# A change to a kernel

A Trainium2 kernel in raw Bass. Each change is traced through the code before it is run; then its result is given, and at the end why.

## The inputs

From the reference program:

~~~python
D_MODEL = 1024
BATCH = 1
SEQ = 512
DEPTH = 1
DEC_BATCH = 8
DEC_SEQ = 8
PAST_LEN = 1024
PAGE_SIZE = 128
C_CONV = 512
CONV_K = 31
N_HEADS = 8
N_KV = 2
HEAD_DIM = 64
HPG = N_HEADS // N_KV
CMP_BLOCK = 32
CMP_STRIDE = 16
CMP_RATIO = CMP_BLOCK // CMP_STRIDE
SEL_BLOCK = 64
N_SEL = 16
WINDOW = 512
Q_BLOCK = 128
ROPE_THETA = 10000.0
FORCE_BONUS = 1000.0
NEG_INF = -1e30
N_GROUPS = 4
EXP_PER_GROUP = 8
N_EXPERTS = N_GROUPS * EXP_PER_GROUP
TOP_K_IN_GROUP = 2
D_EXPERT = 128
EPS = 1e-6
KV_W = N_KV * HEAD_DIM
IN_SPLITS = (2 * C_CONV, N_HEADS * HEAD_DIM, KV_W, KV_W, KV_W, KV_W, KV_W, KV_W, 3 * N_HEADS, 2 * D_MODEL)
IN_COLS = sum(IN_SPLITS)
kernel_name = 'hybrid_conformer_nsa_hmoe_step'
~~~

The reference program's inputs, by name, type and shape:

~~~text
x_prompt: float32 [1, 512, 1024]
x_sample: float32 [8, 8, 1024]
cache_k_cmp: float32 [1, 80, 128, 2, 64]
cache_v_cmp: float32 [1, 80, 128, 2, 64]
cache_k_sel: float32 [1, 80, 128, 2, 64]
cache_v_sel: float32 [1, 80, 128, 2, 64]
state_k_win: float32 [1, 8, 512, 2, 64]
state_v_win: float32 [1, 8, 512, 2, 64]
state_conv: float32 [1, 8, 30, 512]
page_table: int32 [8, 8]
g_mix: float32 [1, 1024]
w_in: float32 [1, 1024, 4376]
w_dw: float32 [1, 31, 512]
b_dw: float32 [1, 512]
conv_norm_g: float32 [1, 512]
conv_norm_b: float32 [1, 512]
w_conv_out: float32 [1, 512, 1024]
w_ck1: float32 [1, 32, 64, 64]
b_ck1: float32 [1, 64]
w_ck2: float32 [1, 64, 64]
w_cv1: float32 [1, 32, 64, 64]
b_cv1: float32 [1, 64]
w_cv2: float32 [1, 64, 64]
w_nsa_out: float32 [1, 512, 1024]
w_o: float32 [1, 1024, 1024]
g_ffn: float32 [1, 1024]
w_rg: float32 [1, 1024, 4]
b_rg: float32 [1, 4]
w_re: float32 [1, 1024, 32]
b_re: float32 [1, 32]
w_gate: float32 [1, 32, 1024, 128]
w_up: float32 [1, 32, 1024, 128]
w_down: float32 [1, 32, 128, 1024]
g_final: float32 [1024]
~~~

## The kernel

This version passes the check below. Parts that the changes do not touch are left out, as marked.

~~~python
from contextlib import ExitStack
import numpy as np
import concourse.bass as bass
from concourse import mybir
F32 = mybir.dt.float32
BF16 = mybir.dt.bfloat16
I32 = mybir.dt.int32
U16 = mybir.dt.uint16
U32 = mybir.dt.uint32
ALU = mybir.AluOpType
ACT = mybir.ActivationFunctionType
AX = mybir.AxisListType
P = 128
D = 1024
KD = D // P
# ... lines 16 to 83 left out
J_OUT = len(ORDER)
LATE = [("wo", 0), ("wo", 1), ("n2", 0), ("wo", 2), ("lg", 0), ("n2", 1), ("wo", 3), ("lg", 1), ("n2", 2), ("wo", 4), ("lg", 2), ("n2", 3),
        ("lg", 3), ("n2", 4), ("lg", 4)]
JOB.update({name: J_OUT + 2 * KD + n for n, name in enumerate(LATE)})
J_POS = J_OUT + 2 * KD + len(LATE)
J_INV = J_POS + 1
J_MOE = J_INV + 1
# ... lines 91 to 99 left out
def build(nc, a):
    o = a["outs"]
    with ExitStack() as ctx:
# ... lines 103 to 106 left out
        ps = ctx.enter_context(nc.psum_tensor("ps", [P, SLOTS, 1024], F32))
        def slot(j):
            return ps[:, home_of(j)[0], :]
# ... lines 110 to 121 left out
        def claim(pe, j, it=None, per=0, after=()):
            wants = [want(x, it, per, 1) for x in after]
            if home_of(j)[1]:
                wants.append(want(j, it, per, 0))
            highest(pe, emptied, wants)
# ... lines 127 to 165 left out
        ident = sb("ident", [P, P])
# ... lines 167 to 332 left out
        s_dve = sem("s_dve")
# ... lines 334 to 448 left out
        firsts, at = [(ident[:, :], a["c_ident"])], 0
# ... lines 450 to 485 left out
        def _(sp):
# ... lines 487 to 623 left out
            def freed(x, what):
                take(sp, J_MOE + 4 * ((x - HOMES_W) // 2) + what)
# ... lines 626 to 658 left out
            with sp.If(more < NE):
                for x in range(2 * NUSUAL, 2 * NPAIR):
                    _, e = over(x)
# ... lines 662 to 711 left out
        def _(pool):
# ... lines 713 to 863 left out
            def rows_out(p):
                result_of(pool, J_MOE + 4 * p + 2, J_MOE + 4 * p + 3)
                pool.indirect_dma_start(a["yscratch"][0:2 * T, :], bass.IndirectOffsetOnAxis(ap=slots_of[:, 1, blocks_of(p):blocks_of(p) + 1], axis=0), ye[p % 2], None,
                                        bounds_check=2 * T - 1, oob_is_err=False).then_inc(s_ye[p % 2], 16)
            def rows_of(p0, p1):
                for p in range(p0, min(p0 + 4, p1)):
                    if p >= 4:
                        take(pool, J_MOE + 4 * (p - 4))
                    rows_in(p)
                for p in range(p0, p1):
                    if p + 4 < p1:
                        take(pool, J_MOE + 4 * p)
# ... lines 876 to 883 left out
        def _(act):
# ... lines 885 to 1096 left out
            def activate(p):
                j = J_MOE + 4 * p
# ... lines 1099 to 1102 left out
            def results(p):
                j = J_MOE + 4 * p
# ... lines 1105 to 1133 left out
        def _(dve):
# ... lines 1135 to 1550 left out
            take(dve, J_POS)
            at, total = slot(J_POS)[:, 0:NT * NE], slot(J_POS)[:, 512:512 + NE]
# ... lines 1553 to 1557 left out
            give(V.tensor_tensor(at_place, jump, at, ALU.add), J_POS)
            result_of(dve, J_POS)
# ... lines 1560 to 1569 left out
            take(dve, J_INV)
            st.do(V.tensor_scalar(found[:, 0, :], slot(J_INV)[:, 0:NPAIR], 64.0, None, ALU.mult))
            give(V.tensor_tensor(found[:, 1, :], found[:, 0, :], slot(J_INV)[:, NPAIR:2 * NPAIR], ALU.add), J_INV)
            result_of(dve, J_INV)
# ... lines 1574 to 1598 left out
            def put_rows(p):
                j = J_MOE + 4 * p
# ... lines 1601 to 1603 left out
            def gate_up(p):
                j, s = J_MOE + 4 * p, p % 2
# ... lines 1606 to 1643 left out
        def _(pe):
            mm = nc.tensor.matmul
            tr = nc.tensor.transpose
            def project(j, weights, x, n_k):
                claim(pe, j)
# ... lines 1649 to 1654 left out
            fill(tr(slot(j)[:, 0:N_VEC], vec_rows[:, :], ident[0:N_VEC, 0:N_VEC]), j)
            def row_turned(i):
                j, n = JOB["norm", i], TS[i]
                pe.wait_ge(s_xs, i + 1)
                claim(pe, j)
                for k in range(KD):
                    last = tr(slot(j)[:, k * P:k * P + n], xs[0:n, i, k * P:(k + 1) * P], ident[0:n, 0:n])
                fill(last, j)
            def keys_values(i):
                j = JOB["kv", i]
                result_of(pe, JOB["norm", i])
                claim(pe, j)
# ... lines 1667 to 1690 left out
            claim(pe, j)
            for c in range(CC):
                for half in range(2):
                    at = (c // 2) * 512 + (c % 2) * 240 + half * 120
                    last = tr(slot(j)[:, at:at + 120], cst[0:120, half, c * P:(c + 1) * P], ident[0:120, 0:120])
            fill(last, j)
            j = JOB["wdw"]
            claim(pe, j)
            for c in range(CC):
                last = tr(slot(j)[:, c * TAPS:(c + 1) * TAPS], wdr[:, c * P:(c + 1) * P], ident[0:TAPS, 0:TAPS])
# ... lines 1701 to 1705 left out
            def keys_turned(s):
                j = JOB["kt", s]
                claim(pe, j)
                pe.wait_ge(s_rope, NT)
                for i in range(NT):
                    last = tr(slot(j)[:, i * P:i * P + TS[i]], rot[on(h, i), i, s, :], ident[on(h, i), on(h, i)])
                fill(last, j)
            def raw_turned(n, *us):
                for u in us:
# ... lines 1715 to 1718 left out
                    claim(pe, j)
                    for k in range(KD):
                        last = tr(slot(j)[:, k * P:(k + 1) * P], raw[r % 2][:, (u % 2) * KD + k, :], ident[:, :])
                    fill(last, j)
            def own_turned(n):
# ... lines 1724 to 1726 left out
                claim(pe, j)
                for k in range(16):
                    last = tr(slot(j)[:, k * STR_P:(k + 1) * STR_P], src[0:STR_P, k, :], ident[0:STR_P, 0:STR_P])
                fill(last, j)
            def compress_first(n):
# ... lines 1732 to 1734 left out
                claim(pe, j)
# ... lines 1736 to 1740 left out
                claim(pe, j)
# ... lines 1742 to 1748 left out
            def rotated(c):
                j = JOB["rope", c]
                result_of(pe, JOB["q", c])
                claim(pe, j)
# ... lines 1753 to 1773 left out
            claim(pe, j)
            for c in range(CC):
                result_of(pe, JOB["ga", c])
            for c in range(CC):
                tr(slot(j)[0:PAD, c * P:(c + 1) * P], aP[:, c, SEQ:SEQ + PAD], ident[:, :])
                last = tr(slot(j)[0:NS_TOK, C + c * P:C + (c + 1) * P], anew[:, c, :], ident[:, :])
# ... lines 1780 to 1788 left out
            claim(pe, j)
# ... lines 1790 to 1806 left out
            claim(pe, j)
# ... lines 1808 to 1812 left out
            claim(pe, j)
# ... lines 1814 to 1827 left out
            def merge_gates(*ns):
                for n in ns:
                    j = JOB["mg", n]
                    claim(pe, j)
# ... lines 1832 to 1846 left out
            def turns(u):
                x = unit[u]
                for g in range(NKV):
# ... lines 1850 to 1852 left out
                    for n in range(x.n_br * x.nb):
                        last = tr(turned[g][:, n * P:(n + 1) * P], x.prob[:, g, n * P:(n + 1) * P], ident[:, :])
# ... lines 1855 to 1876 left out
            def cmp_turns(c):
                pe.wait_ge(s_cnorm, c + 1)
                for qt in range(QT):
                    last = tr(cbank[0:2 * STR_P, qt * P:(qt + 1) * P], Pc[c % 2][:, qt * NKV:(qt + 1) * NKV, :].rearrange("p g k -> p (g k)"), ident[:, :])
# ... lines 1881 to 1906 left out
            def keys(pair, *ns):
                for n in ns:
                    j = JOB["keys", pair, n]
                    pe.wait_ge(*((s_kin[n], 32 * (pair + 1)) if n < 2 else (s_kw, 32 * (pair + 1))))
                    claim(pe, j)
                    for p in range(NPG):
                        src = kraw[n][:, p, :] if n < 2 else kwraw[:, p // WB, p % WB, :]
                        last = tr(slot(j)[:, p * P:(p + 1) * P], src, ident[:, :])
                    fill(last, j)
            def over_channels(j, x):
                claim(pe, j)
# ... lines 1918 to 1921 left out
            def small_scores(pair):
# ... lines 1923 to 1925 left out
                claim(pe, j)
# ... lines 1927 to 1937 left out
            def cmp_turned(pair):
                j = JOB["pcn", pair]
                pe.wait_ge(s_pcn, pair + 1)
                claim(pe, j)
                fill(tr(slot(j)[:, 0:P], pcn, ident[:, :]), j)
            def importance(pair):
                j = JOB["imp", pair]
                result_of(pe, JOB["pcn", pair])
                claim(pe, j)
                fill(mm(slot(j)[:, 0:NSELB], pcT[0:NCS, :], ovl[0:NCS, :], start=True, stop=True), j)
            def over_heads(pair):
                j = JOB["head", pair]
                result_of(pe, JOB["imp", pair])
                claim(pe, j)
                fill(mm(slot(j)[:, 0:NSELB], hsum[:, :], imp[pair % 2][:, 0, :], start=True, stop=True), j)
            def outputs_turned(pair):
                j = JOB["turn", pair]
                result_of(pe, JOB["out", pair])
                claim(pe, j)
                fill(tr(slot(j)[:, 0:P], osb, ident[:, :]), j)
            def sample_pair(pair):
# ... lines 1959 to 1961 left out
                claim(pe, j)
# ... lines 1963 to 1974 left out
                claim(pe, j)
                for n in range(8):
                    last = tr(slot(j)[:, n * P:(n + 1) * P], x[:, n * P:(n + 1) * P], ident[:, :])
                fill(last, j)
                j = JOB["pt2", pair]
                claim(pe, j)
                for n in range(4):
                    tr(slot(j)[:, n * P:(n + 1) * P], x[:, (8 + n) * P:(9 + n) * P], ident[:, :])
                for n in range(2):
                    tr(slot(j)[0:DS, 512 + n * P:512 + (n + 1) * P], x[:, CMP0 - 2 * DS + n * DS:CMP0 - DS + n * DS], ident[:, :])
                fill(tr(slot(j)[0:NCS, 768:896], x[:, CMP0:PW], ident[:, :]), j)
# ... lines 1986 to 1990 left out
                for b in range(2):
                    pe.wait_ge(s_vin[b], 32 * (pair + 1))
                j = JOB["out", pair]
                claim(pe, j)
                rows_b = [slice(b * 64, b * 64 + 64) for b in range(2)]
                O = [slot(j)[r, 0:P] for r in rows_b]
                for n in range(8):
                    if n == 4:
                        result_of(pe, JOB["pt", pair])
                    for b in range(2):
                        mm(O[b], PTs[:, n, rows_b[b]], vsel[b][:, n, :], start=n == 0, stop=False, skip_group_check=True)
                result_of(pe, JOB["pt2", pair])
                for n in range(WB):
                    for b in range(2):
                        mm(O[b], PTs[:, 8 + n, rows_b[b]], vwin[:, b, n, :], start=False, stop=False, skip_group_check=True)
                for n in range(2):
                    for b in range(2):
                        mm(O[b], PTn[0:DS, n, rows_b[b]], vst[0:DS, b, n, :], start=False, stop=False, skip_group_check=True)
                for b in range(2):
                    last = mm(O[b], PTn[0:NCS, 2, rows_b[b]], vst[0:NCS, b, 2, :], start=False, stop=True, skip_group_check=True)
                fill(last, j)
                if more:
                    importance(pair + 1)
                    over_heads(pair + 1)
            keys(0, 0, 1)
            merge_gates(0, 1, 2, 3)
            conv_done(pe)
            over_channels(JOB["mean"], cv)
            merge_gates(4, 5, 6, 7)
            keys(0, 2)
            merge_gates(8, 9)
            pe.wait_ge(s_sqd, CC)
            over_channels(JOB["var"], sq)
            merge_gates(*range(10, 22))
            small_scores(0)
            merge_gates(22, 23)
            cmp_turned(0)
            merge_gates(24)
            importance(0)
            merge_gates(25)
            over_heads(0)
            merge_gates(26)
            for pair in range(PAIRS):
                sample_pair(pair)
            outputs_turned(PAIRS - 1)
            pe.wait_ge(s_silc, CC)
            pe.wait_ge(s_wout, 16 * (1 + 2 * HPG))
            result_of(pe, J_OUT - 2, J_OUT - 1)
            pe.wait_ge(s_oT, HPG)
            for m in range(KD):
                mc = slice(m * P, (m + 1) * P)
                project(J_OUT + 2 * m, lambda k: wco[:, k, mc], cv, CC)
                project(J_OUT + 2 * m + 1, lambda k: wno[k][:, mc], oT, HPG)
            pe.wait_ge(s_wo, 16)
            pe.wait_ge(s_merged, KD)
            def merged_out(i):
                j = JOB["wo", i]
                claim(pe, j)
                if i < QT:
                    for lo in (0, 512):
                        for k in range(KD):
                            last = mm(slot(j)[:, lo:lo + 512], xT[:, k, i * P:(i + 1) * P], wo[:, k, lo:lo + 512], start=k == 0, stop=k == KD - 1)
                else:
                    for k in range(KD):
                        for b in range(2):
                            last = mm(slot(j)[b * NS_TOK:(b + 1) * NS_TOK, b * 512:(b + 1) * 512], xT[:, k, SEQ:T], wo[:, k, b * 512:(b + 1) * 512],
                                      start=k == 0, stop=k == KD - 1)
                fill(last, j)
            def normed_turned(i):
                j, n = JOB["n2", i], TS[i]
                pe.wait_ge(s_xs, NT + i + 1)
                claim(pe, j)
                for k in range(KD):
                    last = tr(slot(j)[:, k * P:k * P + n], xs2[0:n, i, k * P:(k + 1) * P], ident[0:n, 0:n])
                fill(last, j)
            def logits(i):
                j, n = JOB["lg", i], TS[i]
                result_of(pe, JOB["n2", i])
                pe.wait_ge(s_wr, 16 * 6)
                claim(pe, j)
                for k in range(KD):
                    last = mm(slot(j)[0:n, 0:NR], xT[:, k, i * P:i * P + n], wr[:, k, :], start=k == 0, stop=k == KD - 1)
                fill(last, j)
            merged_out(0)
            merged_out(1)
            normed_turned(0)
            for i in range(2, NT):
                merged_out(i)
                logits(i - 2)
                normed_turned(i - 1)
# ... lines 2081 to 2096 stand in the diff
                    last = mm(slot(J_INV)[half * BR:(half + 1) * BR, 0:2 * NPAIR].rearrange("p (c a) -> p c a", c=2), in_row[r, x, :],
                              codes[r, x, :, :].rearrange("p c (a b) -> p c a b", b=2)[:, :, :, half], start=x == 0, stop=x == 2 * NT - 1)
            fill(last, J_INV)
            def turn(p):
                j = J_MOE + 4 * p
                pe.wait_ge(s_xe[p % 4], 16 * (p // 4 + 1))
                claim(pe, j)
                for k in range(KD):
                    last = tr(slot(j)[:, k * P:(k + 1) * P], xe[p % 4].rearrange("c (p k) -> c p k", k=KD)[:, :, k], ident[:, :])
                fill(last, j)
            def gates_ups(p):
                j = J_MOE + 4 * p
                claim(pe, j + 1, after=(j,))
                for x in (2 * p, 2 * p + 1):
                    pe.wait_ge(s_we[x % HOMES_W], 32 * (x // HOMES_W + 1))
                for k in range(KD):
                    for u in range(2):
                        last = mm(slot(j + 1)[u * BR:(u + 1) * BR, 0:2 * F], xeT[p % 2][:, k, u * BR:(u + 1) * BR], wgu[(2 * p + u) % HOMES_W][:, :, k, :],
                                  start=k == 0, stop=k == KD - 1)
                fill(last, j + 1)
            def hidden(p):
                pe.wait_ge(s_hid, p + 1)
                tr(slot(J_MOE + 4 * p + 1)[:, 512:512 + P], hid[p % 2], ident[:, :]).then_inc(s_hidT, 1)
            def downs(p):
                j = J_MOE + 4 * p
                for half in range(2):
                    claim(pe, j + 2 + half, after=(j + 1,) if half == 0 else ())
                    if half == 0:
                        for x in (2 * p, 2 * p + 1):
                            pe.wait_ge(s_wd[x % HOMES_W], 16 * (x // HOMES_W + 1))
                    for u in range(2):
# ... lines 2128 to 2133 stand in the diff
                for p in range(p0, p1):
                    gates_ups(p)
                    if p > p0:
                        downs(p - 1)
                    hidden(p)
                    if p + 2 < p1:
                        turn(p + 2)
                downs(p1 - 1)
            experts(0, NUSUAL)
            pe.wait_ge(s_eid, 2)
            more = more_blocks(pe)
            with pe.If(more < NE):
                experts(NUSUAL, NPAIR)
WEIGHTS = ("x_prompt x_sample cache_k_cmp cache_v_cmp cache_k_sel cache_v_sel state_k_win state_v_win state_conv page_table g_mix "
           "w_in w_dw b_dw conv_norm_g conv_norm_b w_conv_out w_ck1 b_ck1 w_ck2 w_cv1 b_cv1 w_cv2 w_nsa_out w_o g_ffn w_rg b_rg "
           "w_re b_re w_gate w_up w_down g_final").split()
KVP, KVS = (1, 1, SEQ, NKV, HD), (1, DB, DS, NKV, HD)
OUTS = [("y_prompt", (1, SEQ, D)), ("y_sample", (DB, DS, D)),
        ("k_cmp_p", KVP), ("v_cmp_p", KVP), ("k_sel_p", KVP), ("v_sel_p", KVP), ("k_win_p", KVP), ("v_win_p", KVP), ("conv_p", (1, 1, PAD, C)),
        ("k_cmp_s", KVS), ("v_cmp_s", KVS), ("k_sel_s", KVS), ("v_sel_s", KVS),
        ("k_win_s", (1, DB, WIN, NKV, HD)), ("v_win_s", (1, DB, WIN, NKV, HD)), ("conv_s", (1, DB, PAD, C))]
def constants():
    f = np.float32
    def bf16(x):
        return (np.ascontiguousarray(x, f).view(np.uint32) >> 16).astype(np.uint16)
    pos = np.concatenate([np.arange(SEQ), np.tile(PAST + np.arange(DS), DB)]).astype(f)
    inv = (f(10000.0) ** (-np.arange(HD // 2, dtype=f) * f(2.0) / f(HD))).astype(f)
    ang = (pos[:, None] * inv[None, :]).astype(f)
    cos, sin = np.cos(ang).astype(f), np.sin(ang).astype(f)
    def by_row(x):
        full = np.zeros((NT * P, 32), f)
        full[:T] = x
        return np.ascontiguousarray(full.reshape(NT, P, 32).transpose(1, 0, 2))
    q = np.arange(P)
    t = np.arange(SEQ)
    n = np.arange(32)
    cmask = np.where(n[None, :] * 16 + 31 <= t[:, None], 0.0, NEG).reshape(QT, P, 32).transpose(1, 0, 2)
    row_t = q % DS
    j8 = np.arange(DS)
    rmask = np.stack([np.where(j8[None, :] <= row_t[:, None], NEG, 0.0), np.where(j8[None, :] <= row_t[:, None], 0.0, NEG)], 1)
    perm = np.zeros((P, P), f)
    for b in range(P):
        e = b % HD
        if e < 32:
            perm[b + 32, b] = -1.0
        else:
            perm[b - 32, b] = 1.0
    seq, g, tt = q // 64, q % 64 // 32, q % DS
    hs = ((seq[:, None] == seq) & (g[:, None] == g) & (tt[:, None] == tt)).astype(f)
    i, j = np.arange(HD)[:, None], np.arange(NSELB)[None, :]
    ov = ((i * 16 < (j + 1) * SELB) & (i * 16 + 32 > j * SELB)).astype(f)
    bonus = np.zeros((P, NSELB), f)
    bonus[:, [0, NSELB - 2, NSELB - 1]] = 1000.0
    return {
        "c_ident": np.eye(P, dtype=f), "c_identb": bf16(np.eye(P)),
        "c_causal": bf16(np.where(q[None, :] <= q[:, None], 0.0, NEG)), "c_cmask": bf16(cmask),
        "c_rmask": bf16(rmask), "c_perm": perm, "c_hsum": hs, "c_ovl": ov,
        "c_jidx": np.tile(np.arange(1, NSELB + 1, dtype=f), (P, 1)), "c_bonus": bonus,
        "c_anyok": (q >= 31).astype(f)[:, None], "c_ones": np.full((P, P), 1.0 / C, f), "c_pmod": np.stack([q % 8, q % 32, q < HD, q >= HD], 1).astype(f), "c_mhalf": np.full((P, 8), -0.5, f),
        "c_cosT": np.ascontiguousarray(np.tile(cos.T, (4, 1))), "c_sinT": np.ascontiguousarray(np.tile(sin.T, (4, 1))),
        "c_cosR": by_row(cos), "c_sinR": by_row(sin),
        "c_idx": np.concatenate([np.arange(NG, 0, -1), np.arange(EPG, 0, -1), BR * np.arange(NE),
                                 np.arange(N_OVER), BR * np.arange(1, MAX_OVER + 1)]).astype(f)[None, :],
        "c_tri": np.where(q[:, None] < q[None, :], 1.0 / C, 0.0).astype(f), "c_zero": np.zeros((1, D), f),
    }
def kernel(**inputs):
    import concourse.bacc as bacc
    from concourse.bass_utils import run_bass_kernel_spmd
    nc = bacc.Bacc("TRN2", target_bir_lowering=False, num_devices=1)
    arrays, args = {}, {}
    for name, x in list((n, np.ascontiguousarray(inputs[n])) for n in WEIGHTS) + list(constants().items()):
        arrays[name] = x
        args[name] = nc.dram_tensor(name, x.shape, mybir.dt.from_np(x.dtype), kind="ExternalInput").ap()
    for name in ("xscratch", "yscratch"):
        args[name] = nc.dram_tensor(name, (NBLK * BR, D), F32).ap()
    args["gscratch"] = nc.dram_tensor("gscratch", (NS_TOK, 3 * NH), F32).ap()
    args["outs"] = {name: nc.dram_tensor("out_" + name, shape, F32, kind="ExternalOutput").ap() for name, shape in OUTS}
    build(nc, args)
    r = run_bass_kernel_spmd(nc, [arrays], core_ids=[0])
    return tuple(r.results[0]["out_" + name] for name, _ in OUTS)
~~~

## The check

Each version is built for the chip and then run in the instruction-level simulator with its race detector on. The run must end, and the outputs must be finite and agree with the reference within bounds. A version can fail by a data race, a semaphore race, a deadlock, NaN or inf, wrong values, a read of memory that it has not written, or a refusal by the build. The simulator fills memory that was never written with NaN and refuses most reads of bytes that still belong to an earlier tile.

## Change 1, to the kernel above

~~~diff
--- before.py
+++ after.py
@@ -2081,16 +2081,20 @@
             logits(3)
             normed_turned(4)
             logits(4)
+            def busy(j, n):
+                claim(pe, j)
+                for _ in range(n):
+                    tr(slot(j)[:, 0:P], ident[:, :], ident[:, :])
+            busy(J_POS, 16)
             pe.wait_ge(s_chosen, QT)
-            claim(pe, J_POS)
             at = slot(J_POS)
             mm(at[:, 0:NT * NE], ones_b, so_far[:, 0:NT * NE], start=True, stop=False, skip_group_check=True)
             mm(at[:, 0:QT * NE], tri_b, chosen[:, 0:QT * NE], start=False, stop=True, skip_group_check=True)
             pe.wait_ge(s_chosen, NT)
             mm(at[:, QT * NE:NT * NE], tri_b[0:NS_TOK, :], chosen[0:NS_TOK, QT * NE:], start=False, stop=True, skip_group_check=True)
             fill(mm(at[:, 512:512 + NE], ones_b, so_far[:, NT * NE:], start=True, stop=True), J_POS)
+            busy(J_INV, 36)
             pe.wait_ge(s_onehot, 3)
-            claim(pe, J_INV)
             for x in range(2 * NT):
                 r = on(h, x % NT)
                 for half in range(2):
@@ -2128,6 +2132,7 @@
                         last = mm(slot(j + 2 + half)[u * BR:(u + 1) * BR, 0:512], hidT[p % 2][:, u * BR:(u + 1) * BR],
                                   wdn[(2 * p + u) % HOMES_W][:, half * 512:(half + 1) * 512], start=True, stop=True)
                     fill(last, j + 2 + half)
+            busy(J_MOE, 52)
             def experts(p0, p1):
                 for p in (p0, p0 + 1):
                     turn(p)
~~~

### Trace

1. Hunks in order.
 - Hunk 1a defines `busy(j, n)`: one `claim(pe, j)`, then n transposes of `ident` into `slot(j)[:, 0:P]`, columns 0..127 of the slot's first bank, with no increment.
 - Hunk 1b: `busy(J_POS, 16)` goes before `pe.wait_ge(s_chosen, QT)`, and the old `claim(pe, J_POS)` goes away.
 - Hunk 1c: `busy(J_INV, 36)` goes before `pe.wait_ge(s_onehot, 3)`, and the old `claim(pe, J_INV)` goes away.
 - Hunk 2: `busy(J_MOE, 52)` precedes `def experts`; `turn(0)` still claims `J_MOE`.

2. Is the new instruction legal? Output is F32 PSUM (`ps` is F32) of 128 x 128; both inputs are `ident`, allocated as `sb("ident", [P, P])`. The form `tr(slot(j)[:, 0:P], osb, ident[:, :])` has the same output and identity. One output is 128 fp32, 512 bytes, inside one 2 KiB bank. `ident` is filled from `a["c_ident"]`, and PE has already used it in `normed_turned(4)`, just above, so it is loaded. The loop name `_` is local to `busy`, so the engine function's name is untouched.

3. Does a removed claim leave a slot unguarded? `busy` begins with `claim(pe, j)`, so the claims of `J_POS` and `J_INV` are still issued, before the first write rather than after the semaphore wait. The previous tenant's readers are covered by `wants.append(want(j, it, per, 0))` and `highest(pe, emptied, wants)`. The bodies of `want`, `highest` and `home_of` are left out; their arguments here are the same as before.

4. The dropped shelter of `s_chosen`: could that wait alone have ordered an earlier reader of the slot? The transposes now land before `s_chosen` reaches QT. The protocol ties a slot's reuse to its tenants' `give`, for example `give(V.tensor_tensor(at_place, jump, at, ALU.add), J_POS)` on the last of the DVE reads. The claim names the tenant directly, so the shelter is not needed as far as the lines show. The same holds for `s_onehot` and, at `J_MOE`, for `s_xe[0]`.

5. Can the earlier claim deadlock? A claim waits for a tenant with a lower job number. Before `busy(J_POS)` PE has issued everything through `logits(4)`; before `busy(J_INV)` the `J_POS` fill too; before `busy(J_MOE)` the `J_INV` fill. Previously PE also needed both waits before its first write, so swapping their order adds no work that another engine awaits. No cycle appears.

6. Do the dummy values survive in `J_POS`? Trips 0, 8 and 15 all write columns 0..127 with identity. Then `mm(at[:, 0:NT * NE], ..., start=True` writes columns 0..159 on 128 partitions: NT is 5 (QT 4 plus the sample tile) and NE is 32. The Trainium skill's PSUM page says a `first_mm` matmul clears the bank's bits in the written quadrants and overwrites its outputs. All dummy columns are overwritten; the following `start=False` matmuls add onto the fresh sums. Column 512 lies in the second bank and has its own `start=True`.

7. `J_INV`: 36 transposes fill columns 0..127 on all partitions. At x=0, half 0 writes rows 0..BR with `start=x == 0`, then half 1 the other rows, also with start. With two halves covering 128 rows, BR is 64: each half is two whole quadrants, so neither start clears the other's bits. x=1, a middle trip, adds; x=9, the last, stops. DVE reads only columns 0..2*NPAIR, all written. Any identity columns beyond are not read.

8. `J_MOE`: after 52 transposes, `turn(0)` waits `s_xe[0]` for 16, claims again and writes k=0..7, covering columns 0..1023. k=0 replaces the identity. Does the double claim consume a count? It is made of waits only; `fill` is absent from `busy`, so no filled or emptied count moves. A second wait on a reached level passes at once.

9. Are the unsignalled transposes ordered with the real writes and the readers? The TensorE page states that matmuls start and complete in program order, so writes land in issue order and the increment on the later `fill` covers them. The full 128-row transposes share row groups with every following matmul. Readers on DVE or ACT still wait through `take` for that fill, so no reader touches the bank while `busy` runs there.

10. Weighing: no fault found. The riskiest new access is the first `busy(J_POS, 16)` transpose, ahead of `s_chosen`; `claim(pe, j)` inside `busy` closes it. The residue is the unseen bookkeeping of `highest`. The transposes look like filler to keep the array clocked, with results unchanged. Forecast: it passes.

Verdict before the run: it passes the check (chance of passing: 94 in 100).

### Result

The version passed the check.

## Why change 1 passed

A near version failed with a data race:

~~~text
PsumBankConflict: PSUM bank conflict (core 0): DVE READ(ps) and the earlier PE WRITE(ps) both use PSUM bank 5, partitions 0-31, and nothing orders them: the earlier instruction is PE instruction #2072 and engine DVE is only synchronized with PE instructions through #2053.
Prior Instruction I-6713 :  PE Matmult out=[dt.float32@ps_set+2688:[[4096, 128], [1, 128]]] in=[dt.float32@ident_set:[[128, 128], [1, 128]], dt.float32@ident_set:[[128, 128], [1, 128]]] start_tensor_calc=True stop_tensor_calc=True is_transpose=True tile_size=(128, 128) tile_position=(0, 0) 
[cut]
~~~

From that version to this one:

~~~diff
--- before.py
+++ after.py
@@ -2072,7 +2072,4 @@
                     last = mm(slot(j)[0:n, 0:NR], xT[:, k, i * P:i * P + n], wr[:, k, :], start=k == 0, stop=k == KD - 1)
                 fill(last, j)
-            def busy(n):
-                for _ in range(n):
-                    tr(slot(J_POS)[:, 640:640 + P], ident[:, :], ident[:, :])
             merged_out(0)
             merged_out(1)
@@ -2082,21 +2079,21 @@
                 logits(i - 2)
                 normed_turned(i - 1)
-            claim(pe, J_POS)
-            busy(8)
             logits(3)
             normed_turned(4)
-            busy(8)
             logits(4)
+            def busy(j, n):
+                claim(pe, j)
+                for _ in range(n):
+                    tr(slot(j)[:, 0:P], ident[:, :], ident[:, :])
+            busy(J_POS, 16)
             pe.wait_ge(s_chosen, QT)
             at = slot(J_POS)
             mm(at[:, 0:NT * NE], ones_b, so_far[:, 0:NT * NE], start=True, stop=False, skip_group_check=True)
             mm(at[:, 0:QT * NE], tri_b, chosen[:, 0:QT * NE], start=False, stop=True, skip_group_check=True)
-            busy(16)
             pe.wait_ge(s_chosen, NT)
             mm(at[:, QT * NE:NT * NE], tri_b[0:NS_TOK, :], chosen[0:NS_TOK, QT * NE:], start=False, stop=True, skip_group_check=True)
             fill(mm(at[:, 512:512 + NE], ones_b, so_far[:, NT * NE:], start=True, stop=True), J_POS)
-            busy(36)
+            busy(J_INV, 36)
             pe.wait_ge(s_onehot, 3)
-            claim(pe, J_INV)
             for x in range(2 * NT):
                 r = on(h, x % NT)
@@ -2136,5 +2133,5 @@
                                   wdn[(2 * p + u) % HOMES_W][:, half * 512:(half + 1) * 512], start=True, stop=True)
                     fill(last, j + 2 + half)
-            busy(52)
+            busy(J_MOE, 52)
             def experts(p0, p1):
                 for p in (p0, p0 + 1):
~~~

The easiest place to break is a dummy write into a slot whose job is already filled and being read. `busy(J_INV, 36)` runs right after `fill(mm(at[:, 512:512 + NE], ...), J_POS)`, when DVE may read `slot(J_POS)`. It is kept right by `claim(pe, j)` inside `busy`, for the slot of a job not yet filled; the next `fill` on PE then covers the transposes. The bodies of `claim`'s helpers are left out.

The near version's `busy(n)` always wrote `slot(J_POS)[:, 640:640 + P]`, and its `busy(36)` stood after the J_POS fill with no claim. The message's offset 2688 is 2 x 1024 + 640, so slot 2, second half, bank 5: the bank of `slot(J_POS)[:, 512:512 + NE]`, which DVE names `total`. DVE was synchronized through #2053, likely that fill; #2072 is 19 later, which fits the 19th of the 36 transposes. The reader is likely the DVE use of `total`. The columns are disjoint (512..543 against 640..767), yet the bank is shared. The deciding rule, from the message and the Trainium skill's PSUM page, is that two engines on one bank and quadrant need an order, whatever the addresses. `busy(52)` in the near version had no claim either; it was not run that far, and whether the wait on `s_onehot` before it ordered it is not shown.

On a chip. No chip run of this version is shown, and a pass in the simulator leaves that open.

The trace in hindsight. The forecast was right. Step 3, with step 9, decided it: the claim precedes the first dummy write and the later `fill` covers it. The near run bears out the bank rule behind step 9. Recounted: 5 x 32 = 160 columns, x ends at 9, `turn(0)` waits for 16 and writes 8 x 128 = 1024 columns. Steps 3, 4, 5 and 8 rested on the unseen `want`, `highest` and `home_of`; step 5's lower job number and step 8's repeated claim were guesses. The pass settles, for the checker, that the earlier claims neither race nor deadlock and that claiming `J_MOE` twice does no harm.

To carry over. When filler matmuls are added between jobs, check that each burst targets a slot claimed for a job not yet filled, and judge conflicts by bank and quadrant, not by columns.
